# A change to a kernel

A Trainium2 kernel in raw Bass. Each change is traced through the code before it is run; then its result is given, and at the end why.

## The inputs

From the reference program:

~~~python
D_MODEL = 2048
BATCH = 1
SEQ = 128
DEPTH = 2
DEC_BATCH = 1
DEC_SEQ = 256
PAST_LEN = 128
GRID_W = 64
EXPAND = 2
E_MIX = EXPAND * D_MODEL
E_A = E_MIX // 2
E_B = E_MIX - E_A
HEAD_DIM = 128
N_HEADS_A = E_A // HEAD_DIM
NA_ROWS = 8
NA_COLS = 16
NA_QB = 16
NA_KS = NA_QB + NA_COLS
SHORT_CONV = 3
E_C = E_MIX
CONF_CONV = 31
N_EVEN = (DEPTH + 1) // 2
N_ODD = DEPTH // 2
ALPHA = (2.0 * DEPTH) ** 0.25
BETA = (8.0 * DEPTH) ** -0.25
LN_EPS = 1e-5
NEG_BIG = -1e30
kernel_name = "hybrid_natten_shortconv_conformer_dit_step"
_drawn_inputs = setup_inputs
def setup_inputs(seed: int = 0) -> dict:
    key = jax.random.key(seed)
    ks = jax.random.split(key, 24)
    f32 = jnp.float32
    nrm = lambda k, s: jax.random.normal(k, s, f32)
    return {
        "x_prompt": nrm(ks[0], (BATCH, SEQ, D_MODEL)),
        "x_sample": nrm(ks[1], (DEC_BATCH, DEC_SEQ, D_MODEL)),
        "cache_k": nrm(ks[2], (DEC_BATCH, N_EVEN, PAST_LEN, N_HEADS_A, HEAD_DIM)),
        "cache_v": nrm(ks[3], (DEC_BATCH, N_EVEN, PAST_LEN, N_HEADS_A, HEAD_DIM)),
        "c": nrm(ks[4], (DEC_BATCH, D_MODEL)),
        "c_ctx": nrm(ks[5], (D_MODEL,)),
        "w_ada": nrm(ks[6], (DEPTH, D_MODEL, 3 * D_MODEL)) * D_MODEL ** -0.5,
        "b_ada": nrm(ks[7], (DEPTH, 3 * D_MODEL)) * 0.01,
        "ln_g": 1.0 + 0.01 * nrm(ks[8], (DEPTH, D_MODEL)),
        "ln_b": 0.01 * nrm(ks[9], (DEPTH, D_MODEL)),
        "w_in_even": nrm(ks[10], (N_EVEN, D_MODEL, 4 * E_A + 4 * E_B)) * D_MODEL ** -0.5,
        "conv_short_w": nrm(ks[11], (N_EVEN, SHORT_CONV, E_B)) * SHORT_CONV ** -0.5,
        "rpb": 0.02 * nrm(ks[12], (N_EVEN, N_HEADS_A, 2 * NA_ROWS - 1, 2 * NA_COLS - 1)),
        "w_out_even": nrm(ks[13], (N_EVEN, E_MIX, D_MODEL)) * (E_MIX ** -0.5) * BETA,
        "w_in_odd": nrm(ks[14], (N_ODD, D_MODEL, 3 * E_C)) * D_MODEL ** -0.5,
        "conv_conf_w": nrm(ks[15], (N_ODD, CONF_CONV, E_C)) * CONF_CONV ** -0.5,
        "conv_conf_b": 0.01 * nrm(ks[16], (N_ODD, E_C)),
        "ln_conf_g": 1.0 + 0.01 * nrm(ks[17], (N_ODD, E_C)),
        "ln_conf_b": 0.01 * nrm(ks[18], (N_ODD, E_C)),
        "w_out_odd": nrm(ks[19], (N_ODD, E_C, D_MODEL)) * (E_C ** -0.5) * BETA,
    }
def setup_inputs(seed=0):
    import zlib
    import numpy as np
    out = dict(_drawn_inputs(seed))
    spreads = {}
    factors = {'cache_k': 4.48,
     'cache_v': 4.059,
     'b_ada': 5.251,
     'ln_g': 12.908,
     'ln_b': 12.911,
     'rpb': 200.0,
     'conv_conf_b': 23.292,
     'ln_conf_g': 200.0,
     'ln_conf_b': 200.0}
    for name, (base, spread) in spreads.items():
        noise = np.random.default_rng([zlib.crc32(name.encode()), seed]).standard_normal(out[name].shape)
        drawn = base * np.exp(spread * noise) if base else spread * noise
        out[name] = __import__('jax').numpy.asarray(drawn.astype(out[name].dtype))
    for name, factor in factors.items():
        out[name] = (out[name] * factor).astype(out[name].dtype)
    return out
~~~

## The kernel

This version passes the check below. Parts that the changes do not touch are left out, as marked.

~~~python
from contextlib import ExitStack
import concourse.bass as bass
from concourse import mybir
ALU = mybir.AluOpType
ACT = mybir.ActivationFunctionType
AX_X = mybir.AxisListType.X
F32 = mybir.dt.float32
F32R = mybir.dt.float32r
ds = bass.ds
P = 128
D = 2048
KD = D // P
TC, TL = 128, 256
T = TC + TL
E_MIX = 4096
KE = E_MIX // P
HEADS = 16
GRID_W = 64
# ... lines 19 to 22 left out
RPB_R, RPB_C = 2 * NA_ROWS - 1, 2 * NA_COLS - 1
SCALE = float(P) ** -0.5
TAPS = 31
HALO = TAPS // 2
ALPHA = 4.0 ** 0.25
LN_EPS = 1e-5
SLAB_K = 8
RING = 4
# ... lines 31 to 38 left out
class Phase:
    def __init__(self, before, bodies, order, first=0):
        self.bodies, self.order = bodies, order
# ... lines 42 to 44 left out
        self.nraw, self.nw, self.na = len(order), len(self.weights), len(self.maps)
# ... lines 46 to 59 left out
    def w(self, i, k):
        return self.w0 + k + i * self.nw
# ... lines 62 to 65 left out
    def bank(self, i, s):
        n = self.strip0 + s
        return n % RING, n // RING + 1 + i * (self.nstrips // RING)
    def low(self, i, k):
        return k % 2, self.w0 // 2 + k // 2 + i * (self.nw // 2) + 1 + RING // 2
# ... lines 71 to 75 left out
CHUNK = 4 * P
# ... lines 77 to 90 left out
EVEN = Phase(FIRST, HEADS, _order, first=1)
# ... lines 92 to 103 left out
    first = len(ODD_STRIPS)
# ... lines 105 to 107 left out
RAMP = [(k, t) for t in range(6) for k in range(3)] + [(0, 6), (0, 7)] + [(k, t) for t in (6, 7) for k in (1, 2)]
# ... lines 109 to 120 left out
ODD = Phase(OUT0, 1, _order)
ODD_STRIP = {name: s for s, name in enumerate(ODD_STRIPS)}
ODD_LAST = [ODD.weights.index((s, 1)) for s in range(ODD.nstrips)]
PAIRS_ODD = ODD.nw // 2
NORM_FROM = ODD_TAIL // 2 + 5
NORM = {NORM_FROM + n: range(4 * n, 4 * n + 4) for n in range(KE // 4)}
SPLIT = {PAIRS_ODD - 2 + n: range(4 * n, 4 * n + 4) for n in range(KE // 4)}
def odd_ready(n):
    return [(s, name) for s, name in enumerate(ODD_STRIPS) if ODD_LAST[s] in (2 * n - 2, 2 * n - 1)]
OUT1 = Phase(ODD, 4, OUT_SLABS)
EVEN_SECTIONS = [2, 1, 0, 3, 5, 6, 4, 7]
V_, K_, Q_, GA_, CG_, XIN_, BG_, GB_ = range(8)
ADDED = {}
# ... lines 134 to 146 stand in the diff
    def enter(self, i, per):
        self.base += self.k
        self.i, self.per, self.k = i, per, 0
    def leave(self, bodies):
        assert self.k == self.per, (self.k, self.per)
        self.base += self.per * bodies
# ... lines 153 to 156 left out
def program(nc, xT, w_ada, w_in_even, w_out_even, w_in_odd, w_out_odd, params, conf_w, rpb,
            cache_k, cache_v, mask, ident, yT, new_k, new_v):
    ctx = ExitStack()
    with ctx:
        sb = lambda name, shape, dt=F32: nc.alloc_sbuf_tensor(name, [P] + shape, dt)
        sem = lambda name: ctx.enter_context(nc.semaphore(name))
# ... lines 163 to 169 left out
        h_hi = placed("h_hi", [KD, T], F32R, at)
        h_lo = placed("h_lo", [KD, T], F32R, at + KD * T * 4)
        o_hi = placed("o_hi", [KE, T], F32R, at)
        at, _ = arena("mixed", KE * T * 4)
        o = placed("o", [KE, T], F32, at)
        o_lo = placed("o_lo", [KE, T], F32R, at)
        maps = [placed(f"map{m}", [2, CHUNK], F32, at + m * 8 * CHUNK) for m in range(MAP_RING)]
        raw = [sb(f"raw{s}", [SLAB_K, P]) for s in range(RING)]
        raw_flat = [r[:].rearrange("p t n -> p (t n)") for r in raw]
        w_hi = [sb(f"w_hi{s}", [SLAB_K, P], F32R) for s in range(RING)]
        w_lo = [sb(f"w_lo{s}", [SLAB_K, P], F32R) for s in range(RING)]
        par = sb("par", [N_PARAMS])
        cond = sb("cond", [KD, 32])
        mod = sb("mod", [6, KD, 2])
        mod_next = sb("mod_next", [2, KD, 2])
        eyes = sb("eye", [P + 2])
        eye, pick = eyes[:, 0:P], eyes[:, P:P + 2]
        ones = sb("ones", [P])
        at, _ = arena("blocks", 4 * T * 4)
        full = [placed(f"full{e}", [T], F32, at + e * T * 4) for e in range(2)]
        pivot = placed("pivot", [T], F32, at + 2 * T * 4)
        energy = placed("energy", [T], F32, at + 3 * T * 4)
        at, _ = arena("sums", 4 * T * 4)
# ... lines 193 to 198 stand in the diff
        def scratch(name, shape):
            nonlocal at
            n = 4
            for k in shape:
                n *= k
            t = placed(name, shape, F32, at)
# ... lines 205 to 220 left out
        PADW = T + 3 * HALO
# ... lines 222 to 228 left out
        bank = [nc.alloc_psum_tensor(f"bank{b}", [P, 512], F32) for b in range(8)]
        STRIP = bank[0:4]
        B_V, B_S0, B_S1, B_MISC = 4, 5, 6, 7
        acc = [bank[b][:, 0:PADW - 2 * HALO] for b in (B_V, B_MISC)]
        mean_bank, rstd_bank = bank[B_V][:, 0:T], bank[B_MISC][:, 0:T]
# ... lines 234 to 238 left out
        def par_of(name):
            a, b = PARAMS[name]
            return par[:, a:b]
        raw_landed = [sem(f"raw_landed{s}") for s in range(RING)]
        slots_found = sem("slots_found")
        map_landed = [sem(f"map_landed{m}") for m in range(MAP_RING)]
        map_used = sem("map_used")
        hi_ready = sem("hi_ready")
        lo_ready = [sem("lo_ready_even"), sem("lo_ready_odd")]
        slab_used = sem("slab_used")
        ada_used = sem("ada_used")
        bank_free = [sem(f"bank_free{s}") for s in range(RING)]
        x_landed = [sem(f"x_landed{j}") for j in range(GROUPS)]
        eye_landed, params_landed = sem("eye_landed"), sem("params_landed")
        cond_cleared = sem("cond_cleared")
        conf_w_landed = sem("conf_w_landed")
        cond_ready = sem("cond_ready")
        rows_out, turned, mod_ready = sem("rows_out"), sem("turned"), sem("mod_ready")
        gates_stored, gates_landed = [sem(f"gates_stored{e}") for e in range(2)], [sem(f"gates_landed{e}") for e in range(4)]
        consts_ready = sem("consts_ready")
        dve_step = sem("dve_step")
        full_ready, top_ready = sem("full_ready"), sem("top_ready")
        h_ready = sem("h_ready")
        part_turned, part_summed = sem("part_turned"), sem("part_summed")
        att_T, att_S, att_PT, att_O = (sem(n) for n in ("att_T", "att_S", "att_PT", "att_O"))
        vk_ready, max_ready, exp_ready, recip_ready, p_ready, pt_ready = (
            sem(n) for n in ("vk_ready", "max_ready", "exp_ready", "recip_ready", "p_ready", "pt_ready"))
# ... lines 266 to 271 stand in the diff
        pool_centered = sem("pool_centered")
        mean_done, centered, squared, square_used, scaled, x_ready = (
            sem(n) for n in ("mean_done", "centered", "squared", "square_used", "scaled", "x_ready"))
        u_ready, pivot_ready, pivot_applied, energy_ready = (
# ... lines 276 to 281 stand in the diff
            eng.wait_ge(bank_free[b], value + 1)
        def low_half(eng, ph, i, k):
            slot, _ = ph.raw(i, "w", k)
            mine = ph.w(0, k) % RING
            eng.wait_ge(hi_ready, ph.w(i, k) + 1)
            eng.tensor_tensor(w_lo[mine][:], raw[slot][:], w_hi[mine][:].bitcast(F32), ALU.subtract)\
               .then_inc(lo_ready[k % 2], 1)
        block = ctx.enter_context(nc.Block())
        @block.sync
        def _(sp):
            sp.dma_start(par[:], params).then_inc(params_landed, 16)
            sp.dma_start(eyes[:], ident).then_inc(eye_landed, 16)
            for e in range(2):
                sp.sem_inc(lo_ready[e], RING // 2)
            sp.sem_inc(ada_used, RING)
            def load(ph, i, r, src):
                slot = (ph.raw0 + r) % RING
                kind, k = ph.previous(r)
                if kind == "w":
                    odd, value = ph.low(i, k)
                    sp.wait_ge(lo_ready[odd], value)
                else:
                    sp.wait_ge(ada_used, ph.a(i, k) + 1 + RING)
                sp.sem_inc(slots_found, 1)
                sp.dma_start(raw_flat[slot][:, 0:src.shape[1]], src).then_inc(raw_landed[slot], 16)
# ... lines 307 to 316 left out
            def load_map(n):
                j, a, q = MAPS[n]
                if n >= MAP_RING:
                    sp.wait_ge(map_used, n - MAP_RING + 1)
# ... lines 321 to 328 left out
            with sp.Fori(1, EVEN.bodies) as i:
                for r in range(EVEN.nraw):
                    load_even(i, r)
            for i in range(OUT0.bodies):
                for r, (kind, s, q) in enumerate(OUT0.order):
# ... lines 334 to 336 left out
                        part_q, t = divmod(4 * i + q, 2)
                        load(OUT0, i, r, w_ada[2 * GROUPS + LATE_CHUNK, part_q][:, t * CHUNK:(t + 1) * CHUNK])
            for i in range(ODD.bodies):
                for r, (_, s, _) in enumerate(ODD.order):
                    kind, c = ODD_STRIPS[s]
                    load(ODD, i, r, slab_of(ODD, r, w_in_odd, c + "abg".index(kind) * KE))
# ... lines 343 to 350 stand in the diff
        @block.tensor
        def _(pe):
            for b in range(RING):
                pe.sem_inc(bank_free[b], 1)
            pe.sem_inc(mod_ready, 1)
            def slab(ph, i, k, hi, lo, blocks_ready=None, t0=0, t1=SLAB_K):
                s, q = ph.weights[k]
                b, value = ph.bank(i, s)
                out = STRIP[b][:, 0:T]
                slot = ph.w(0, k) % RING
                odd, ready = ph.low(i, k)
                if t0 == 0:
                    if q == 0:
                        pe.wait_ge(bank_free[b], value)
                    pe.wait_ge(lo_ready[odd], ready)
                for t in range(t0, t1):
                    kk = q * SLAB_K + t
                    last = q == ph.parts - 1 and t == SLAB_K - 1
                    if blocks_ready:
                        pe.wait_ge(blocks_ready[0], blocks_ready[1] + kk + 1)
                    pe.matmul(out, w_hi[slot][:, t, :], hi[:, kk, :], start=(kk == 0), stop=False)
                    pe.matmul(out, w_hi[slot][:, t, :], lo[:, kk, :], start=False, stop=False)
                    mm = pe.matmul(out, w_lo[slot][:, t, :], hi[:, kk, :], start=False, stop=last)
                if t1 == SLAB_K:
                    mm.then_inc(slab_used, 1)
            def map_slots(j, a, q):
# ... lines 377 to 381 left out
                for g in range(4):
                    kk, n = 2 * q + g, first + g // 2
                    mm = pe.matmul(bank[B_S1 + a][32 * g:32 * g + 32, 0:CHUNK], cond[:, kk, :],
                                   maps[n % MAP_RING][:, g % 2, :], start=(q == 0), stop=(q == PARTS - 2))
                    if g % 2:
                        mm.then_inc(map_used, 1)
            def turn_rows(j, a):
                pe.wait_ge(rows_out, 2 * j + a + 1)
                pe.wait_ge(mod_ready, j + 1)
                for b in range(4):
                    n = 2 * (4 * a + b)
                    mm = pe.matmul(bank[B_S0][:, n:n + 2], rows[:, a, b * P:(b + 1) * P], pick, start=True, stop=True)
                mm.then_inc(turned, 1)
# ... lines 395 to 425 left out
            def even_head(i, first):
# ... lines 427 to 452 left out
                for k in range(2 * BG_, 2 * BG_ + 3):
                    slab(EVEN, i, k, h_hi, h_lo)
                pe.wait_ge(p_ready, i + 1)
                for j in range(3):
                    for qt in range(2):
                        n = 2 * j + qt
                        pe.transpose(bank[B_S0 + n // 4][:, n % 4 * P:(n % 4 + 1) * P],
                                     prob[:, qt * 3 * P + j * P:qt * 3 * P + (j + 1) * P], eye)
                pe.transpose(bank[B_S1][:, 2 * P:3 * P], prob[:, 6 * P:7 * P], eye).then_inc(att_PT, 1)
                slab(EVEN, i, 2 * BG_ + 3, h_hi, h_lo)
# ... lines 463 to 465 left out
                for j, v in enumerate((vk[:, 1, :], vk[:, 2, :], cv[:])):
                    mm = pe.matmul(bank[B_V][:, TC:T], v, probT[:, 2 * j:2 * j + 2, :].rearrange("p a b -> p (a b)"),
                                   start=(j == 0), stop=(j == 2))
                mm.then_inc(att_O, 1)
            even_head(0, True)
            with pe.Fori(1, EVEN.bodies) as i:
                even_head(i, False)
            def pivot_sum(tile):
# ... lines 474 to 491 stand in the diff
                pe.wait_ge(energy_ready, CLEARED[call] + CALLS[call])
                pe.matmul(bank[B_S0][:, 0:T], ones[:], energy[:], start=True, stop=False)
            def last_blocks(call, src, tiles, blocks, ready, count):
                for t in tiles:
                    pe.wait_ge(ready, count + t + 1)
                    mm = pe.matmul(bank[B_S1][:, 0:T], ones[:], src[:, t, :], start=False, stop=(t == blocks - 1))
                    if t == blocks - 1:
                        mm.then_inc(mean_done, 1)
                    pe.wait_ge(squared, BEFORE[call] + t + 1)
                    pe.wait_ge(square_used, BEFORE[call] + t)
                    pe.matmul(bank[B_S0][:, 0:T], ones[:], square[t % 2][:], start=False, stop=(t == blocks - 1))\
                      .then_inc(square_used, 1)
# ... lines 504 to 510 stand in the diff
                if k == 12:
                    pe.wait_ge(u_ready, 1)
                    pivot_sum(o[:, 0, :])
                if k == ODD_TAIL + 6:
                    gathered(1)
                    last_blocks(1, o, (KE - 2, KE - 1), KE, u_ready, 0)
            out_projection(OUT1, 1)
        @block.scalar
        def _(act):
# ... lines 520 to 523 left out
            def high_half(ph, i, k):
                slot, turn = ph.raw(i, "w", k)
                mine = ph.w(0, k) % RING
                act.wait_ge(raw_landed[slot], 16 * (turn + 1))
                act.wait_ge(slab_used, ph.w(i, k) + 1)
                act.activation(w_hi[mine][:], raw[slot][:], ACT.Copy).then_inc(hi_ready, 1)
# ... lines 530 to 536 left out
            for t in range(KD):
                act.wait_ge(full_ready, t + 1)
                act.activation(h_hi[:, t, :], full[t % 2][:], ACT.Copy).then_inc(top_ready, 1)
# ... lines 540 to 546 left out
            def last_gate(i):
                act.wait_ge(slab_used, EVEN.used(i, GB_))
                act.activation(sgb[:], STRIP[GB_ % RING][:, 0:T], ACT.Silu).then_inc(bank_free[GB_ % RING], 1)
            def even_head(i, first):
                def strip_out(s, to, func):
                    act.wait_ge(slab_used, EVEN.used(i, s))
                    act.activation(to, STRIP[s % RING][:, 0:T], func).then_inc(bank_free[s % RING], 1)
# ... lines 554 to 597 left out
            for k in range(4):
                act.activation(o_hi[:, k, :], o[:, k, :], ACT.Copy).then_inc(osplit_top, 1)
            last_gate(HEADS - 1)
            for k in range(4, SLAB_K):
                act.activation(o_hi[:, k, :], o[:, k, :], ACT.Copy).then_inc(osplit_top, 1)
            def out_projection(ph, layer):
                def advance(n):
                    k = n - 2
                    if SLAB_K <= k < KE:
                        if k == SLAB_K:
                            act.wait_ge(head_done, HEADS + 1)
                            act.wait_ge(slab_used, ph.w0 + RING)
                        act.activation(o_hi[:, k, :], o[:, k, :], ACT.Copy).then_inc(osplit_top, 1)
                def body(i, first, last):
                    for pair in range(8):
# ... lines 613 to 615 left out
                        if not (last and pair == 7):
                            split_high(ph, i, pair + 1)
                        if first and layer:
                            odd_step(PAIRS_ODD + pair)
                        elif first:
                            for n in STEPS_OF.get(pair, ()):
# ... lines 622 to 627 stand in the diff
                    body(i, i == 0, bool(layer) and i == ph.bodies - 1)
            def square_of(call, t, src, ready, count):
                act.wait_ge(ready, count + t + 1)
# ... lines 631 to 646 stand in the diff
                               bias=mod_next[:, 1, t, 1:2], scale=mod_next[:, 0, t, 1:2]).then_inc(full_ready, 1)
                act.wait_ge(full_ready, KD + t + 1)
                act.activation(h_hi[:, t, :], made[t % 3], ACT.Copy).then_inc(top_ready, 1)
                if t in (10, 11):
                    high_half(ODD, 0, t - 6)
            for e in range(2):
                act.sem_inc(gates_stored[e], 16)
            def gate_out(s, c):
                act.wait_ge(slab_used, ODD.used(0, s))
                act.wait_ge(gates_stored[c % 2], 16 * (c // 2 + 1))
                b, _ = ODD.bank(0, s)
                act.activation(sg[c % 2][:], STRIP[b][:, 0:T], ACT.Silu).then_inc(bank_free[b], 1)
                evicted(act, ODD, 0, s)
                act.dma_start(gates[c], sg[c % 2][:]).then_inc(gates_stored[c % 2], 16)
            def sigmoid_out(s, c):
                act.wait_ge(slab_used, ODD.used(0, s))
                if c >= 2:
                    evicted(act, ODD, 0, ODD_STRIP["a", c - 2])
                b, _ = ODD.bank(0, s)
                act.activation(sig[c % 2][:], STRIP[b][:, 0:T], ACT.Sigmoid).then_inc(bank_free[b], 1)
# ... lines 667 to 671 left out
            def odd_step(n):
                for k in SPLIT.get(n, ()):
                    act.wait_ge(mixed_ready, k + 1)
                    if k == 0:
                        act.wait_ge(slab_used, ODD.w(0, ODD.nw - 5) + 1 + RING)
                    if k == KD // 2:
                        act.wait_ge(slab_used, OUT1.w0 + RING)
                    act.activation(o_hi[:, k, :], o[:, k, :], ACT.Copy).then_inc(osplit_top, 1)
# ... lines 680 to 685 left out
            for n in range(PAIRS_ODD):
# ... lines 687 to 691 left out
                if n > 1:
                    split_high(ODD, 0, n + 1)
# ... lines 694 to 700 left out
                    elif kind == "b" and c > 3:
                        square_of(1, c - 2, o, u_ready, 0)
                if n == ODD_TAIL // 2 + 2:
                    square_of(1, KE - 2, o, u_ready, 0)
                if n == ODD_TAIL // 2 + 3:
                    square_of(1, KE - 1, o, u_ready, 0)
# ... lines 707 to 718 stand in the diff
        def _(dve):
            steps = Steps()
            def step(ins):
                ins.then_inc(dve_step, 1)
                dve.wait_ge(dve_step, steps.passed())
            def alternate(ins, chains=2, starts=False):
# ... lines 725 to 730 left out
            def modulate(layer, t):
                if t >= 2:
                    dve.wait_ge(h_ready, layer * KD + t - 1)
                for c, (a, b) in enumerate(((0, TC), (TC, T))):
                    ins = dve.tensor_scalar(full[t % 2][:, a:b], x[:, t, a:b],
                                            mod[:, 3 * layer + 1, t, c:c + 1], mod[:, 3 * layer, t, c:c + 1],
                                            ALU.mult, ALU.add)
                ins.then_inc(full_ready, 1)
            def input_low(layer, t):
                dve.wait_ge(top_ready, layer * KD + t + 1)
# ... lines 741 to 743 left out
                dve.tensor_tensor(h_lo[:, t, :], made[t % 3] if layer else full[t % 2][:], h_hi[:, t, :].bitcast(F32),
                                  ALU.subtract).then_inc(h_ready, 1)
# ... lines 746 to 756 left out
            dve.memset(ones[:], 1.0).then_inc(consts_ready, 1)
            dve.wait_ge(params_landed, 16)
            def row_out(j, a):
# ... lines 760 to 762 left out
                dve.tensor_copy(rows[:, a, :], bank[B_S1 + a][:, 0:CHUNK]).then_inc(rows_out, 1)
            def finish(j):
                dve.wait_ge(turned, 2 * j + 2)
                for a in range(2):
# ... lines 767 to 769 left out
                    ins = dve.scalar_tensor_tensor(mod[:, a, 4 * j:4 * j + 4, :], got, float(a), bb, ALU.add, ALU.add)
# ... lines 771 to 780 left out
            def even_head(i, first):
# ... lines 782 to 784 left out
                def map_ahead():
                    k = left.pop(0)
                    slot, turn = EVEN.raw(i, "a", k)
                    dve.wait_ge(raw_landed[slot], 16 * (turn + 1))
                    for t in range(2):
                        for c in range(2):
                            w, by = raw_flat[slot][:, t * CHUNK:(t + 1) * CHUNK], cond[:, 2 * k + t, c:c + 1]
                            to = part[:, c, :]
                            if k == t == 0:
                                ins = dve.tensor_scalar(to, w, by, None, ALU.mult)
                            else:
                                ins = dve.scalar_tensor_tensor(to, w, by, to, ALU.mult, ALU.add)
# ... lines 797 to 831 left out
                ins = dve.tensor_tensor(cx[:, 2 + TC:2 + T], STRIP[XIN_ % RING][:, TC:T], mix[:, TC:T], ALU.mult)
# ... lines 833 to 835 left out
                for tap in range(3):
                    wt = par_of("short_w")[:, ds(i + tap * KD, 1)]
                    for a, b, z in ((0, TC, 0), (TC, T, 1)):
                        src, dst = cx[:, a + z + tap:b + z + tap], mix[:, a:b]
                        if tap == 0:
                            ins = dve.tensor_scalar(dst, src, wt, None, ALU.mult)
                        else:
                            ins = dve.scalar_tensor_tensor(dst, src, wt, dst, ALU.mult, ALU.add)
# ... lines 844 to 858 left out
                ins = dve.tensor_tensor(mix, mix, STRIP[BG_ % RING][:, 0:T], ALU.mult)
# ... lines 860 to 902 left out
            def out_projection(ph, layer):
# ... lines 904 to 907 left out
                def body(i, first, last):
                    for pair in range(8):
# ... lines 910 to 927 left out
                        if i == 1 and pair == 2:
                            dve.wait_ge(pivot_ready, 2 * layer + 1)
                            step(dve.tensor_scalar(bank[B_S0][:, 0:T], bank[B_S1][:, 0:T], 1.0 / P, None, ALU.mult))
                            for t in range(4):
                                dve.wait_ge(z_added, 4 * layer + t + 1)
                                dve.tensor_tensor(x[:, t, :], x[:, t, :], bank[B_S0][:, 0:T], ALU.subtract)\
                                   .then_inc(z_ready, 1)
                        if i == 1 and pair in (3, 4, 5):
                            for t in range(4 * pair - 8, 4 * pair - 4):
                                if layer:
                                    dve.wait_ge(x_ready, t + 1)
                                dve.scalar_tensor_tensor(x[:, t, :], x[:, t, :], ALPHA, bank[B_S0][:, 0:T],
                                                         ALU.mult, ALU.subtract).then_inc(x_scaled, 1)
                        for s in {6: (0, 1), 7: (2, 3)}.get(pair, ()):
# ... lines 942 to 944 left out
                            for c, (a, b) in reversed(tuple(enumerate(((0, TC), (TC, T))))):
                                g = mod[:, 3 * layer + 2, t, c:c + 1]
                                ins = dve.scalar_tensor_tensor(x[:, t, a:b], STRIP[s][:, a:b], g, x[:, t, a:b],
# ... lines 948 to 951 left out
                            else:
                                ins.then_inc(z_ready, 1)
                                dve.wait_ge(z_ready, KD * layer + t + 1)
                            dve.sem_inc(bank_free[s], 1)
# ... lines 956 to 959 left out
            def late_product(i, m):
                slot, turn = OUT0.raw(i, "a", m)
                dve.wait_ge(raw_landed[slot], 16 * (turn + 1))
                for c in range(2):
                    w, by, to = raw_flat[slot][:, 0:CHUNK], cond[:, 4 * i + m, c:c + 1], part_late[:, c, :]
                    if i == m == 0:
                        ins = dve.tensor_scalar(to, w, by, None, ALU.mult)
                    else:
                        ins = dve.scalar_tensor_tensor(to, w, by, to, ALU.mult, ALU.add)
                ins.then_inc(ada_used, 1)
                dve.wait_ge(ada_used, OUT0.a(i, m) + 1 + RING)
            def sum_late():
                dve.wait_ge(part_turned, LATE_CHUNK + 1)
                for h, b in enumerate((B_V, B_MISC)):
                    at0 = LATE_CHUNK * 8 + 4 * KD + 4 * h
                    ins = dve.tensor_reduce(mod_flat[:, at0:at0 + 4],
                                            bank[b][:, 0:4 * P].rearrange("p (a b) -> p a b", a=4), AX_X, ALU.add)
                step(ins)
                ada_bias((5, 6))
            def next_modulation():
                g, b = (par_of(n)[:, 0:KD].rearrange("p (t c) -> p t c", c=1).to_broadcast([P, KD, 2])
                        for n in ("ln_g", "ln_b"))
                step(dve.tensor_tensor(mod_next[:, 0, :, :], mod[:, 4, :, :], g, ALU.mult))
                step(dve.tensor_tensor(mod_next[:, 1, :, :], mod[:, 4, :, :], b, ALU.mult))
                step(dve.tensor_tensor(mod_next[:, 1, :, :], mod_next[:, 1, :, :], mod[:, 3, :, :], ALU.add))
            def moments(call, width, mean=None):
                dve.wait_ge(mean_done, call + 1)
                dve.tensor_scalar(pivot[:], bank[B_S1][:, 0:T], 1.0 / width, None, ALU.mult).then_inc(mean_known, 1)
                dve.wait_ge(mean_known, call + 1)
                step(dve.scalar_tensor_tensor(rstd[:], bank[B_S1][:, 0:T], 1.0 / width, pivot[:], ALU.mult, ALU.mult))
                if mean is not None:
                    step(dve.tensor_copy(mean, pivot[:]))
# ... lines 992 to 1012 stand in the diff
                    dve.tensor_scalar(made[t % 3][:, 0:TC], x[:, t, 0:TC], mod_next[:, 0, t, 0:1],
                                      mod_next[:, 1, t, 0:1], ALU.mult, ALU.add).then_inc(context_ready, 1)
                    if t >= 2:
                        input_low(1, t - 2)
                    if t == 12:
                        odd, ready = ODD.low(0, 2)
                        dve.wait_ge(lo_ready[odd], ready)
                        low_half(dve, ODD, 0, 4)
# ... lines 1021 to 1042 stand in the diff
                step(dve.memset(acc[e], 0.0))
            dve.wait_ge(conf_w_landed, 16)
            def conv_tap(e, c, tap):
                src = up[e][:, tap:tap + PADW - 2 * HALO]
                wt = cw[:, ds(c, 1), tap:tap + 1].rearrange("p a b -> p (a b)")
                a = acc[tap % 2]
                if tap == 0:
                    ins = dve.tensor_scalar(a, src, wt, par_of("conf_b")[:, ds(c, 1)], ALU.mult, ALU.add)
                elif tap == 1:
                    for a0, b0, z in ((0, TC, 0), (TC, T, HALO)):
                        ins = dve.scalar_tensor_tensor(a[:, a0 + z:b0 + z], src[:, a0 + z:b0 + z], wt, pivot[:, a0:b0],
                                                       ALU.mult, ALU.subtract)
                elif tap < TAPS - 1:
                    ins = dve.scalar_tensor_tensor(a, src, wt, a, ALU.mult, ALU.add)
# ... lines 1057 to 1059 left out
                to = o[:, ds(c, 1), :].rearrange("p a b -> p (a b)")
                for a0, b0, z in ((0, TC, 0), (TC, T, HALO)):
                    ins = dve.scalar_tensor_tensor(to[:, a0:b0], src[:, a0 + z:b0 + z], wt, a[:, a0 + z:b0 + z],
                                                   ALU.mult, ALU.add)
                step(ins)
                for a0, b0, z in ((0, TC, 0), (TC, T, HALO)):
                    ins = dve.tensor_tensor(to[:, a0:b0], to[:, a0:b0], acc[1][:, a0 + z:b0 + z], ALU.add)
                ins.then_inc(u_ready, 1)
                dve.wait_ge(u_ready, c + 1)
            def product(c):
                s = ODD_STRIP["a", c]
                dve.wait_ge(slab_used, ODD.used(0, s))
# ... lines 1072 to 1075 left out
                dve.tensor_tensor(u[:, 2 * HALO + TC:2 * HALO + T], STRIP[b][:, TC:T], sig[c % 2][:, TC:T], ALU.mult)\
                   .then_inc(bank_free[b], 1)
                evicted(dve, ODD, 0, s)
            product(0)
            for c in range(KE):
                for tap in range(TAPS):
                    conv_tap(c % 2, c, tap)
                if c == 1:
                    dve.wait_ge(pivot_ready, 2)
                    step(dve.tensor_scalar(pivot[:], bank[B_S1][:, 0:T], 1.0 / P, None, ALU.mult))
                    for t in range(2):
                        ins = dve.tensor_tensor(o[:, t, :], o[:, t, :], pivot[:], ALU.subtract)
                    ins.then_inc(pivot_applied, 1)
                if c < KE - 1:
                    product(c + 1)
            moments(1, E_MIX, mean_bank)
            dve.wait_ge(rstd_ready, 2)
            odd, ready = ODD.low(0, 2 * NORM_FROM)
            dve.wait_ge(lo_ready[odd], ready)
            for n in range(NORM_FROM, PAIRS_ODD):
# ... lines 1096 to 1102 stand in the diff
            pool.memset(cond[:], 0.0).then_inc(cond_cleared, 1)
            pool.sem_inc(kt_free, 1)
            def skew_of(first, last, dr0, dr1):
                at = first * RPB_R * RPB_C + (dr0 + NA_ROWS - ROWS) * RPB_C + NA_COLS - GRID_W
                src = bass.AP(rpb.tensor, at, [[RPB_R * RPB_C, last - first], [RPB_C, dr1 - dr0], [0, GRID_W],
                                               [1, SKEW_W - 1]])
                pool.dma_start(skew[first:last, dr0:dr1, :, 0:SKEW_W - 1], src).then_inc(skewed, 16)
            pool.wait_ge(h_ready, KD // 4)
# ... lines 1111 to 1114 left out
            def bias_of(i):
# ... lines 1116 to 1123 left out
                pool.tensor_tensor(bias[:], bias[:], msk[:], ALU.add).then_inc(bias_ready, 1)
# ... lines 1125 to 1133 left out
            pool.wait_ge(h_ready, KD)
# ... lines 1135 to 1143 left out
            def add_with_square(call, t, src, ready, count):
                pool.wait_ge(ready, count + t + 1)
                pool.wait_ge(total_ready, CLEARED[call] + t)
                pool.tensor_tensor(total[:], total[:], src[:, t, :], ALU.add).then_inc(total_ready, 1)
                pool.wait_ge(squared, BEFORE[call] + t + 1)
                pool.wait_ge(energy_ready, CLEARED[call] + t)
                pool.tensor_tensor(energy[:], energy[:], square[t % 2][:], ALU.add).then_inc(energy_ready, 1)
                pool.wait_ge(energy_ready, CLEARED[call] + t + 1)
                pool.sem_inc(square_used, 1)
            def clear_sums(call, width):
                if call:
                    pool.wait_ge(mean_done, call)
                    pool.wait_ge(square_used, BEFORE[call])
                pool.memset(total[:], 0.0).then_inc(total_ready, 1)
                pool.memset(energy[:], LN_EPS * width / P).then_inc(energy_ready, 1)
            def odd_step(n):
                for k in NORM.get(n, ()):
                    pool.wait_ge(gates_landed[k % 4], 16 * (k // 4 + 1))
                    pool.wait_ge(us_ready, k + 1)
                    pool.tensor_tensor(o[:, k, :], o[:, k, :], lg[k % 4][:], ALU.mult).then_inc(mixed_ready, 1)
            def out_projection(ph, layer):
                def body(i, first, last):
                    for pair in range(8):
                        ends = i == ph.bodies - 1 and pair == 7
# ... lines 1168 to 1171 left out
                        for t in ADDED.get((i, pair), ()):
                            if t < POOLED:
                                add_with_square(2 * layer, t, x, z_ready, KD * layer)
                        if ends and not last:
# ... lines 1176 to 1183 left out
            odd, ready = ODD.low(0, 0)
            pool.wait_ge(lo_ready[odd], ready)
            low_half(pool, ODD, 0, 2)
            pool.wait_ge(mean_known, 1)
            for t in range(2, KD):
                pool.tensor_tensor(x[:, t, :], x[:, t, :], pivot[:], ALU.subtract).then_inc(pool_centered, 1)
# ... lines 1190 to 1193 left out
            odd, ready = ODD.low(0, 4)
            pool.wait_ge(lo_ready[odd], ready)
# ... lines 1196 to 1223 left out
def kernel(**inputs):
# ... lines 1225 to 1238 left out
    cond = np.stack([a["c_ctx"], a["c"][0]], axis=0)
# ... lines 1240 to 1265 left out
~~~

## The check

Each version is built for the chip and then run in the instruction-level simulator with its race detector on. The run must end, and the outputs must be finite and agree with the reference within bounds. A version can fail by a data race, a semaphore race, a deadlock, NaN or inf, wrong values, a read of memory that it has not written, or a refusal by the build. The simulator fills memory that was never written with NaN and refuses most reads of bytes that still belong to an earlier tile.

## Change 1, to the kernel above

~~~diff
--- before.py
+++ after.py
@@ -134,13 +134,15 @@
 for _t in range(KD):
     _body, _pair = (1, 3 + _t) if _t < 4 else (_t // 4 + 1, 1 + _t % 4) if _t < KD - 4 else (3, 6 + (_t > KD - 4))
     ADDED.setdefault((_body, _pair), []).append(_t)
-POOLED = KD - 2
+POOLED = KD - 1
 CALLS = (POOLED, KE - 2, POOLED)
 BEFORE = (0, KD, KD + KE)
 CLEARED = (1, 2 + POOLED, 3 + POOLED + KE - 2)
 CENTERED_BY_DVE = (0, 2, 4, 6, 8, 10)
 CENTERED_BY_POOL = tuple(t for t in range(KD) if t not in CENTERED_BY_DVE)
-LAST_ORDER = (0, 1, 2, 3, 4, 5, 6, 7, 8, 9, 10, 11, 12, 13, 14, 15)
+CENTERED_EARLY = (0,)
+AFFINE_BY_DVE = (6, 11, 15)
+AFFINE_BY_ACT = tuple(t for t in range(KD) if t not in AFFINE_BY_DVE)
 class Steps:
     def __init__(self):
         self.base, self.k, self.i, self.per = 0, 0, 0, 0
@@ -193,6 +195,7 @@
         total = placed("total", [T], F32, at)
         rstd = placed("rstd", [T], F32, at + T * 4)
         square = [placed(f"square{e}", [T], F32, at + (2 + e) * T * 4) for e in range(2)]
+        mean_col, square_col, var_col, rstd_col = (rstd[:, 4 * n:4 * n + 3] for n in range(4))
         part = placed("part", [2, CHUNK], F32, at)
         at, _ = arena("mixer_scratch", SCRATCH)
         base = at
@@ -266,6 +269,7 @@
         head_done = sem("head_done")
         skewed, bias_landed, cache_landed, bias_ready = (
             sem(n) for n in ("skewed", "bias_landed", "cache_landed", "bias_ready"))
+        affine_done = sem("affine_done")
         kv_stored, kt_free, y_stored = sem("kv_stored"), sem("kt_free"), sem("y_stored")
         osplit_top, osplit_ready = sem("osplit_top"), sem("osplit_ready")
         z_added, z_ready, x_scaled, total_ready = (sem(n) for n in ("z_added", "z_ready", "x_scaled", "total_ready"))
@@ -276,6 +280,8 @@
             sem(n) for n in ("u_ready", "pivot_ready", "pivot_applied", "energy_ready"))
         mean_taken, mean_known, context_ready = sem("mean_taken"), sem("mean_known"), sem("context_ready")
         inv_var_ready, rstd_ready = sem("inv_var_ready"), sem("rstd_ready")
+        sums_ready, mean_col_ready, mean_spread, rstd_spread = (
+            sem(n) for n in ("sums_ready", "mean_col_ready", "mean_spread", "rstd_spread"))
         un_ready, us_ready, mixed_ready = (sem(n) for n in ("un_ready", "us_ready", "mixed_ready"))
         def evicted(eng, ph, i, s):
             b, value = ph.bank(i, s)
@@ -343,8 +349,11 @@
             with sp.Fori(0, OUT1.bodies) as i:
                 for r, (_, s, _) in enumerate(OUT1.order):
                     load(OUT1, i, r, slab_of(OUT1, r, w_out_odd, i * 4 + s))
-            for n, t in enumerate(LAST_ORDER):
-                sp.wait_ge(x_ready, KD + n + 1)
+            for t in range(KD):
+                if t in AFFINE_BY_DVE:
+                    sp.wait_ge(affine_done, AFFINE_BY_DVE.index(t) + 1)
+                else:
+                    sp.wait_ge(x_ready, KD + AFFINE_BY_ACT.index(t) + 1)
                 sp.dma_start(yT[:, t, :], x[:, t, :]).then_inc(y_stored, 16)
             sp.wait_ge(y_stored, 16 * KD)
             sp.wait_ge(kv_stored, 32 * HEADS)
@@ -474,18 +483,37 @@
                 pe.matmul(bank[B_S1][:, 0:T], ones[:], tile, start=True, stop=True).then_inc(pivot_ready, 1)
             def out_projection(ph, layer):
                 for i in range(ph.bodies):
-                    for k in range(ph.nw if i < ph.bodies - 1 else ph.nw - 1):
+                    for k in range(ph.nw):
                         slab(ph, i, k, o_hi, o_lo, (osplit_ready, KE * layer) if i == 0 and k % 4 == 0 else None)
                         if i == 1 and k == 2:
                             pe.wait_ge(z_added, 4 * layer + 1)
                             pivot_sum(x[:, 0, :])
                         if not layer and i == ph.bodies - 1 and k == 11:
                             turn_late()
-                slab(ph, ph.bodies - 1, ph.nw - 1, o_hi, o_lo, None, 0, SLAB_K // 2)
-                gathered(2 * layer)
-                last_blocks(2 * layer, x, (KD - 2,), KD, z_ready, KD * layer)
-                slab(ph, ph.bodies - 1, ph.nw - 1, o_hi, o_lo, None, SLAB_K // 2, SLAB_K)
-                last_blocks(2 * layer, x, (KD - 1,), KD, z_ready, KD * layer)
+                token_moments(2 * layer, x, KD * layer)
+            def token_columns(b, src, first, last):
+                for n in range(T // P):
+                    mm = pe.matmul(bank[b][:, T + n:T + n + 1], src[:, n * P:(n + 1) * P], ones[:, 0:1],
+                                   start=(first and n == 0), stop=(last and n == T // P - 1))
+                return mm
+            def spread(b, column):
+                for n in range(T // P):
+                    ins = pe.transpose(bank[b][:, n * P:(n + 1) * P], column[:, n:n + 1].to_broadcast([P, P]), eye)
+                return ins
+            def token_moments(call, src, count):
+                pe.wait_ge(total_ready, CLEARED[call] + CALLS[call])
+                token_columns(B_S1, total, True, False)
+                pe.wait_ge(energy_ready, CLEARED[call] + CALLS[call])
+                token_columns(B_S0, energy, True, False)
+                pe.wait_ge(z_ready, count + KD)
+                token_columns(B_S1, src[:, KD - 1, :], False, True).then_inc(sums_ready, 1)
+                pe.wait_ge(squared, BEFORE[call] + KD)
+                pe.wait_ge(square_used, BEFORE[call] + KD - 1)
+                token_columns(B_S0, square[(KD - 1) % 2], False, True).then_inc(square_used, 1)
+                pe.wait_ge(mean_col_ready, call // 2 + 1)
+                spread(B_S1, mean_col).then_inc(mean_spread, 1)
+                pe.wait_ge(rstd_ready, call + 1)
+                spread(B_S0, rstd_col).then_inc(rstd_spread, 1)
             def gathered(call):
                 pe.wait_ge(total_ready, CLEARED[call] + CALLS[call])
                 pe.matmul(bank[B_S1][:, 0:T], ones[:], total[:], start=True, stop=False)
@@ -504,7 +532,22 @@
             out_projection(OUT0, 0)
             def ahead(k, t):
                 slab(ODD, 0, k, h_hi, h_lo, (h_ready, KD) if k in (0, 3) else None, t, t + 1)
-            for k, t in RAMP:
+            HIGH_FIRST = 3
+            for t in range(HIGH_FIRST):
+                pe.wait_ge(top_ready, KD + t + 1)
+                for k in range(3):
+                    if not t:
+                        odd, ready = ODD.low(0, k)
+                        pe.wait_ge(bank_free[ODD.bank(0, k)[0]], ODD.bank(0, k)[1])
+                        pe.wait_ge(lo_ready[odd], ready)
+                    slot, out = ODD.w(0, k) % RING, STRIP[ODD.bank(0, k)[0]][:, 0:T]
+                    pe.matmul(out, w_hi[slot][:, t, :], h_hi[:, t, :], start=(t == 0), stop=False)
+                    pe.matmul(out, w_lo[slot][:, t, :], h_hi[:, t, :], start=False, stop=False)
+                pe.wait_ge(h_ready, KD + t + 1)
+                for k in range(3):
+                    slot, out = ODD.w(0, k) % RING, STRIP[ODD.bank(0, k)[0]][:, 0:T]
+                    pe.matmul(out, w_hi[slot][:, t, :], h_lo[:, t, :], start=False, stop=False)
+            for k, t in RAMP[3 * HIGH_FIRST:]:
                 ahead(k, t)
             for k in range(6, ODD.nw):
                 slab(ODD, 0, k, h_hi, h_lo)
@@ -622,6 +665,8 @@
                                 advance(n)
                         for t in ADDED.get((i, pair), ()):
                             square_of(2 * layer, t, x, z_ready, KD * layer)
+                            if t == KD - 2:
+                                act.activation(rstd[:, T - 1:T], ones[:, 0:1], ACT.Sqrt)
                 for n in () if layer else STEPS_OF[-1]:
                     advance(n)
                 for i in range(ph.bodies):
@@ -631,16 +676,15 @@
                 if BEFORE[call] + t >= 2:
                     act.wait_ge(square_used, BEFORE[call] + t - 1)
                 act.activation(square[t % 2][:], src[:, t, :], ACT.Square).then_inc(squared, 1)
-            def root(call, to):
+            def root(call, to, inverse):
                 act.wait_ge(inv_var_ready, call + 1)
-                act.activation(to, rstd[:], ACT.Sqrt).then_inc(rstd_ready, 1)
+                act.activation(to, inverse, ACT.Sqrt).then_inc(rstd_ready, 1)
             def affine(layer, t):
                 g, b = (par_of(n)[:, layer * KD + t:layer * KD + t + 1] for n in ("ln_g", "ln_b"))
                 act.activation(x[:, t, :], x[:, t, :], ACT.Identity, bias=b, scale=g).then_inc(x_ready, 1)
             out_projection(OUT0, 0)
+            root(0, rstd_col, var_col)
             split_high(ODD, 0, 1)
-            act.activation(cond[:, 0, 0:1], ones[:, 0:1], ACT.Sqrt)
-            root(0, bank[B_S0][:, 0:T])
             for t in range(KD):
                 act.wait_ge(context_ready, t + 1)
                 act.activation(made[t % 3][:, TC:T], x[:, t, TC:T], ACT.Identity,
@@ -707,12 +751,11 @@
                 if n == NORM_FROM - 1:
                     for k in range(4):
                         gate_in(k)
-                    root(1, rstd_bank)
+                    root(1, rstd_bank, rstd[:])
                 odd_step(n)
             out_projection(OUT1, 1)
-            act.activation(cond[:, 0, 0:1], ones[:, 0:1], ACT.Sqrt)
-            root(2, bank[B_S0][:, 0:T])
-            for t in LAST_ORDER:
+            root(2, rstd_col, var_col)
+            for t in AFFINE_BY_ACT:
                 act.wait_ge(scaled, KD + t + 1)
                 affine(1, t)
         @block.vector
@@ -992,21 +1035,34 @@
                 dve.wait_ge(square_used, BEFORE[call] + (KE if call == 1 else KD))
                 step(dve.scalar_tensor_tensor(rstd[:], bank[B_S0][:, 0:T], 1.0 / width, rstd[:], ALU.mult, ALU.subtract))
                 dve.reciprocal(rstd[:], rstd[:]).then_inc(inv_var_ready, 1)
+            def token_moments(call):
+                dve.wait_ge(sums_ready, call // 2 + 1)
+                dve.tensor_scalar(mean_col, bank[B_S1][:, T:T + 3], 1.0 / D, None, ALU.mult).then_inc(mean_col_ready, 1)
+                dve.wait_ge(mean_col_ready, call // 2 + 1)
+                step(dve.tensor_tensor(square_col, mean_col, mean_col, ALU.mult))
+                dve.wait_ge(square_used, BEFORE[call] + KD)
+                step(dve.scalar_tensor_tensor(var_col, bank[B_S0][:, T:T + 3], 1.0 / D, square_col,
+                                              ALU.mult, ALU.subtract))
+                dve.reciprocal(var_col, var_col).then_inc(inv_var_ready, 1)
+                dve.wait_ge(mean_spread, call // 2 + 1)
+            def mean_to_pool():
+                dve.tensor_copy(pivot[:], bank[B_S1][:, 0:T]).then_inc(mean_known, 1)
             def center(t):
-                dve.scalar_tensor_tensor(x[:, t, :], bank[B_S1][:, 0:T], -1.0 / D, x[:, t, :],
-                                         ALU.mult, ALU.add).then_inc(centered, 1)
+                dve.tensor_tensor(x[:, t, :], x[:, t, :], bank[B_S1][:, 0:T], ALU.subtract).then_inc(centered, 1)
             def scale(t):
                 dve.tensor_tensor(x[:, t, :], x[:, t, :], bank[B_S0][:, 0:T], ALU.mult).then_inc(scaled, 1)
             def normalise_input():
-                for t in range(2):
-                    center(t)
-                dve.wait_ge(rstd_ready, 1)
+                center(0)
+                mean_to_pool()
+                dve.wait_ge(rstd_spread, 1)
                 for t in range(KD):
                     if t < 2:
                         dve.wait_ge(centered, t + 1)
                     else:
                         dve.wait_ge(pool_centered, t - 1)
                     scale(t)
+                    if t == 0:
+                        center(1)
                     dve.wait_ge(scaled, t + 1)
                     if t >= 3:
                         dve.wait_ge(h_ready, KD + t - 2)
@@ -1021,22 +1077,29 @@
                 input_low(1, KD - 2)
                 input_low(1, KD - 1)
             def normalise_output():
-                center(0)
-                center(2)
-                dve.wait_ge(rstd_ready, 3)
+                mean_to_pool()
+                for t in CENTERED_EARLY:
+                    center(t)
+                dve.wait_ge(rstd_spread, 2)
                 for t in range(KD):
                     if t in CENTERED_BY_DVE:
                         dve.wait_ge(centered, 2 + CENTERED_BY_DVE.index(t) + 1)
                     else:
                         dve.wait_ge(pool_centered, KD - 2 + CENTERED_BY_POOL.index(t) + 1)
                     scale(t)
-                    if t + 4 in CENTERED_BY_DVE:
+                    if t + 4 in CENTERED_BY_DVE and t + 4 not in CENTERED_EARLY:
                         center(t + 4)
+                    for done in (t - 1,) if t < KD - 1 else (t - 1, t):
+                        if done in AFFINE_BY_DVE:
+                            dve.wait_ge(scaled, KD + done + 1)
+                            g, b = (par_of(n)[:, KD + done:KD + done + 1] for n in ("ln_g", "ln_b"))
+                            dve.tensor_scalar(x[:, done, :], x[:, done, :], g, b, ALU.mult, ALU.add)\
+                               .then_inc(affine_done, 1)
             out_projection(OUT0, 0)
             dve.wait_ge(kv_stored, 32 * HEADS)
             for e in range(2):
                 step(dve.memset(up[e][:], 0.0))
-            moments(0, D)
+            token_moments(0)
             normalise_input()
             step(dve.memset(pivot[:], 0.0))
             for e in range(2):
@@ -1096,7 +1159,7 @@
                 split_low(ODD, 0, n + 1)
                 odd_step(n)
             out_projection(OUT1, 1)
-            moments(2, D)
+            token_moments(2)
             normalise_output()
         @block.gpsimd
         def _(pool):
~~~

### Trace

1. Hunks in order.
   - Constants: `POOLED` goes from 14 to 15. `CALLS` and `CLEARED` follow, and the affine split lists appear.
   - SBUF: four three-column views `mean_col, square_col, var_col, rstd_col` of `rstd`.
   - Semaphores: `affine_done`, `sums_ready`, `mean_col_ready`, `mean_spread`, `rstd_spread`.
   - Sync: the store of `yT` waits on `affine_done` or `x_ready`.
   - PE: `out_projection` drops `gathered(2 * layer)` and both `last_blocks(2 * layer, ...)` calls. `token_moments` uses columns T..T+2 of `B_S0` and `B_S1`, then transposes into columns 0:T. The ramp starts high-first.
   - ACT: a dummy Sqrt into `rstd[:, T - 1:T]`, and `root` takes its source as an argument.
   - DVE: `token_moments` replaces `moments(0, D)` and `moments(2, D)`. `center`, `mean_to_pool` and some affines change.
   - Pool has no hunk.

2. Constants. With `KD` = 16, `CALLS` is (15, 30, 15) and `CLEARED` is (1, 17, 48). `total_ready` takes one increment per clear and one per add. Call 0 runs 1 to 16, call 1 clears at 17 and reaches 47, and call 2 clears at 48 and reaches 63. PE waits for CLEARED + CALLS: 16, 47 and 63. The counts agree, provided each clear runs.

3. `square_used` in call 0. Pool increments for t = 0..14, giving 15. PE waits `BEFORE[call] + KD - 1` = 15 and then adds one, giving 16. DVE waits 16. ACT's square for t = 15 waits for 14, so `square[1]` from t = 13 is free. That sequence is consistent.

4. The column sums. `token_columns` uses `src[:, n*P:(n+1)*P]` as a 128x128 stationary operand and `ones[:, 0:1]` as the moving one. The result is one token per partition in columns 384, 385 and 386, inside the 512 of the bank. Does a second open group harm it? By the Trainium skill's page on PSUM, `first_mm` clears the written bits of the whole bank. Only n == 0 of the first call has start, so columns 385 and 386 find clear bits and overwrite, and later calls accumulate. Only one group is open in each bank, so the sums stand.

5. The spread. `pe.transpose(..., column[:, n:n + 1].to_broadcast([P, P]), eye)` gives out[m, j] = column[j] on every partition. It writes `B_S1` columns 0:T after `mean_col_ready`, when DVE has read 384..386. The `B_S0` spread waits `rstd_ready`, which ACT raises after `inv_var_ready`, itself after DVE's read of `B_S0`. While DVE reads `B_S1` in `center(0)` and `mean_to_pool`, PE writes `B_S0`: different banks. No collision there.

6. Bytes of `rstd`. DVE writes columns 0..10, ACT writes 12..14 and 383. The dummy Sqrt follows ACT's wait on `z_ready` for t = 14, so earlier DVE work is behind it, and it touches no column of the small views. Epsilon still comes from `pool.memset(energy[:], LN_EPS * width / P)`, so the variance is E/D minus the squared mean, with epsilon included.

7. `mean_known`. `mean_to_pool` adds one in `normalise_input` (1), `moments(1, ...)` adds one and waits 2, and `normalise_output` brings 3. Pool's `wait_ge(mean_known, 1)` is met. It now also follows DVE's wait on all 16 `square_used`, so ACT's square of `x[:, 15, :]` precedes Pool's centring of it.

8. The removed block: which signals went with it? `last_blocks` holds `if t == blocks - 1: mm.then_inc(mean_done, 1)`. Before, it ran to its last block three times, for calls 0, 1 and 2, so `mean_done` reached 1, 2, 3. After the diff the only remaining caller is `last_blocks(1, o, (KE - 2, KE - 1), KE, u_ready, 0)`. `token_moments` on PE increments `sums_ready` instead. Thus `mean_done` ends at 1, raised only by call 1.

9. Who still waits on `mean_done`? Two printed pieces, both untouched:
   - `clear_sums`: `if call: pool.wait_ge(mean_done, call)`, so 1 for call 1 and 2 for call 2.
   - `moments`: `dve.wait_ge(mean_done, call + 1)`, and `moments(1, E_MIX, mean_bank)` is still called, so it waits for 2.

   Could an unseen line raise it once more? In the passing code `moments(0, D)` needs 1 and takes it as the signal that call 0's sum matmul is done. The three `last_blocks` calls supply precisely 1, 2, 3, and an extra early increment would have made those waits pass too soon. The diff adds no increment of `mean_done` anywhere. The question stays open in no useful way: the count is short by one.

10. Run through call 1. Call 1's `clear_sums(1, ...)` call itself is in left-out lines, but `CLEARED[1]` = 17 counts its increment and the function's body is printed. Pool waits `mean_done` >= 1. The increment comes from PE in `last_blocks(1, ...)`, after `gathered(1)`, which waits `total_ready` >= 47. Those adds come from Pool after the clear. Pool waits on PE and PE waits on Pool: a cycle. ACT's later gate and sigmoid work never frees banks.

11. Without the clear's placement the end is the same. DVE reaches `moments(1, ...)` and waits `mean_done` >= 2. PE's only increment brings it to 1, and the next PE phase, `out_projection(OUT1, 1)`, never raises it. DVE's split of later weights and all OUT1 output come after that wait, so the run cannot finish.

12. Remaining places, briefly. The high-first ramp takes t = 0..2 for k = 0..2: `bank_free` and `lo_ready` are waited at t = 0, `top_ready` before the high products and `h_ready` before the low one. `RAMP[9:]` then starts at t = 3, so `slab` skips its t0 == 0 waits, which the new loop made. The affine split has 3 on DVE and 13 on ACT. The store indexes each list, and DVE's affine for t = 15 comes after `scale(15)`. These close.

13. Weighing. The sums, banks and aliases of the new moment code hold by the lines quoted. The missing `mean_done` increments are certain on every schedule. They are met first in the second phase, where Pool's clear waits for a signal that PE raises only after Pool's adds. The forecast is a hang, before any output is stored.

Verdict before the run: it deadlocks (chance of passing: 4 in 100).

### Result

The version deadlocked.

~~~text
DeadlockException: Deadlock detected!
simulate(): machine quiescent with 40 timeline(s) still parked — deadlock:
  core 0 I-11677: parked on SemWait { wait: SyncWait { sync_type: semaphore, id: 102, ant_name: Some("raw_landed2"), wait_mode: sem_ge_imm, wait_value: Some(1872), wait_reg: None }, receive_overhead_ns: 4 }
  core 0 I-14221: parked on SemWait { wait: SyncWait { sync_type: semaphore, id: 121, ant_name: Some("slab_used"), wait_mode: sem_ge_imm, wait_value: Some(333), wait_reg: None }, receive_overhead_ns: 11 }
  core 0 I-17207: parked on SemWait { wait: SyncWait { sync_type: semaphore, id: 178, ant_name: Some("mean_done"), wait_mode: sem_ge_imm, wait_value: Some(1), wait_reg: None }, receive_overhead_ns: 8 }
  core 0 I-4579: parked on SemWait { wait: SyncWait { sync_type: semaphore, id: 119, ant_name: Some("lo_ready_even"), wait_mode: sem_ge_imm, wait_value: Some(166), wait_reg: None }, receive_overhead_ns: 29 }
  core 0 I-4592: parked on DeviceAcqu
~~~

## Trying a fix

Steps 8 to 10 found this fault: the printed wait on `mean_done` for 1 (I-17207) is Pool's in `clear_sums(1, ...)`. The message is cut afterwards. A repair must restore counts 1, 2, 3; raising `mean_done` in `token_moments` also serves step 11's wait.

~~~diff
--- before.py
+++ after.py
@@ -281,6 +281,6 @@
         mean_taken, mean_known, context_ready = sem("mean_taken"), sem("mean_known"), sem("context_ready")
         inv_var_ready, rstd_ready = sem("inv_var_ready"), sem("rstd_ready")
-        sums_ready, mean_col_ready, mean_spread, rstd_spread = (
-            sem(n) for n in ("sums_ready", "mean_col_ready", "mean_spread", "rstd_spread"))
+        mean_col_ready, mean_spread, rstd_spread = (
+            sem(n) for n in ("mean_col_ready", "mean_spread", "rstd_spread"))
         un_ready, us_ready, mixed_ready = (sem(n) for n in ("un_ready", "us_ready", "mixed_ready"))
         def evicted(eng, ph, i, s):
@@ -507,5 +507,5 @@
                 token_columns(B_S0, energy, True, False)
                 pe.wait_ge(z_ready, count + KD)
-                token_columns(B_S1, src[:, KD - 1, :], False, True).then_inc(sums_ready, 1)
+                token_columns(B_S1, src[:, KD - 1, :], False, True).then_inc(mean_done, 1)
                 pe.wait_ge(squared, BEFORE[call] + KD)
                 pe.wait_ge(square_used, BEFORE[call] + KD - 1)
@@ -1037,5 +1037,5 @@
                 dve.reciprocal(rstd[:], rstd[:]).then_inc(inv_var_ready, 1)
             def token_moments(call):
-                dve.wait_ge(sums_ready, call // 2 + 1)
+                dve.wait_ge(mean_done, call + 1)
                 dve.tensor_scalar(mean_col, bank[B_S1][:, T:T + 3], 1.0 / D, None, ALU.mult).then_inc(mean_col_ready, 1)
                 dve.wait_ge(mean_col_ready, call // 2 + 1)
~~~

PE raises `mean_done` to 1 after call 0's column sums, to 2 in `last_blocks(1, ...)` and to 3 in call 2, so both clears and `moments(1, ...)` find their counts. Each increment follows PE's reads of `total`, and later increments are ordered behind earlier ones. The remaining risk is a fault that the hang hid: the second phase, the shared bytes of `rstd`, and the output affines have not yet run to the end. Chance of passing: 77 in 100.

The patched version deadlocked.

~~~text
DeadlockException: Deadlock detected!
simulate(): machine quiescent with 17 timeline(s) still parked — deadlock:
  core 0 I-13067: parked on SemWait { wait: SyncWait { sync_type: semaphore, id: 182, ant_name: Some("scaled"), wait_mode: sem_ge_imm, wait_value: Some(27), wait_reg: None }, receive_overhead_ns: 8 }
  core 0 I-13069: parked on DeviceAcquire { device: Engine { engine: Activation, component: WAIT_STAGE }, role: OTHER, parts: DeviceParts { mask: 65535, mode: 0 } }
  core 0 I-13071: parked on DeviceAcquire { device: Engine { engine: Activation, component: WAIT_STAGE }, role: OTHER, parts: DeviceParts { mask: 65535, mode: 0 } }
  core 0 I-13073: parked on DeviceAcquire { device: Engine { engine: Activation, component: WAIT_STAGE }, role: OTHER, parts: DeviceParts { mask: 65535, mode: 0 } }
[cut]
~~~

### A second try, on top of the first

The first fault is gone; another that it hid now shows. ACT waits in `affine(1, t)`'s loop for `scaled` at 27 = KD + t + 1, so t = 10; the message is cut before any DVE line. DVE must have stopped before `scale(10)`, where it waits `centered` for 2 + 5 + 1 = 8. `normalise_input` gives 2. `CENTERED_EARLY = (0,)` gives one, and the loop's `t + 4` reaches only 4, 6, 8 and 10, giving four: 7 in all. Block 2 is never centred, yet later counts let `scale(2)` pass uncentred. The change's `CENTERED_EARLY = (0,)` set this off, since the old code centred 0 and 2 first. A repair must centre block 2 before its scale; naming it in that tuple does so and keeps the index order that the waits assume.

~~~diff
--- before.py
+++ after.py
@@ -141,5 +141,5 @@
 CENTERED_BY_DVE = (0, 2, 4, 6, 8, 10)
 CENTERED_BY_POOL = tuple(t for t in range(KD) if t not in CENTERED_BY_DVE)
-CENTERED_EARLY = (0,)
+CENTERED_EARLY = (0, 2)
 AFFINE_BY_DVE = (6, 11, 15)
 AFFINE_BY_ACT = tuple(t for t in range(KD) if t not in AFFINE_BY_DVE)
~~~

The centring order becomes 0, 2, 4, 6, 8, 10, so `centered` passes 3 to 8 in the order of `CENTERED_BY_DVE`, and block 2 is centred before it is scaled. `scaled` can then reach 32, and `affine_done` reach 3. The run came as far as the last normalisation without a race report. Only the final blocks, their stores and the comparison of values remain untried, so a hidden fault has little room left. Chance of passing: 90 in 100.

The patched version passed the check.

The pass confirms that both faults are cured: the column sums of calls 0 and 2 raise `mean_done`, and block 2 is centred. The first try's "must restore counts 1, 2, 3" was too strict: the waits on `mean_done` could instead have been rewritten to counts that the remaining increments supply, or moved to another signal raised after the same reads. The new moments, spreads, high-first ramp and affine split stay; the name `sums_ready` goes, since `mean_done` does its work. The check took these hunks together, so none is proven alone, and the patched version was not run on a chip.

## Why change 1 failed

The rule comes from the code: a `wait_ge` passes only if enough increments can happen before it. Before the change, `last_blocks` ran to its last block for calls 0, 1 and 2, and those three increments served the waits of the second and third clears and of every `moments` call; the first clear has no such wait.

The second fault falls under the same rule, applied to a loop that looks ahead. A loop that centres block `t + 4` starts at 4, so the early tuple has to name every DVE block below 4. Before the change, `center(0)` and `center(2)` did that.

A chip would hang too, since nothing would raise the semaphore; the Trainium skill's page "Debugging Trainium Hangs" lists unsatisfiable waits as a cause.

The trace in hindsight. The forecast of a hang was right, and steps 8 to 10 decided it. Recounted, 16, 47, 63 and 15, 16 hold.

Step 13 is false in "before any output is stored": DVE's `dve.wait_ge(kv_stored, 32 * HEADS)` stands before `token_moments(0)`, so the key and value stores finish before the second phase; only `yT` is missing.

Step 10 rested on a left-out `clear_sums(1, ...)` call, inferred from `CLEARED[1]` = 17; the parked wait for 1 supports it. Step 11's wait for 2 was never shown failing by itself, but the first try's run went past it once the count was restored.

The trace missed the second fault. Step 1 names `center` among the changed pieces but not the tuple `CENTERED_EARLY`, and steps 12 and 13 pass over it. So the "Remaining places" of step 12 were not all of them, and its "These close" does not hold for the output affines: `scale(10)` and the later scales that they wait for were never reached. Step 6 is false in "DVE writes columns 0..10" if it is read for the whole of `rstd`'s use, since `moments(1, ...)` still writes every column of `rstd`; of the new views DVE writes 0..2, 4..6 and 8..10. The tuple has no part in the wait on `mean_done`, and the first hang hid its fault until the first try. The patched version keeps the column sums, spreads and high-first ramp, so what the trace concluded of them stands under this check.

To carry over. When a change removes a block that raises a semaphore, count the increments left and compare them with every remaining wait on it, including absolute values in functions on other engines that the diff does not touch. Count a look-ahead loop in the same way: list the blocks that it reaches and those that must be done before it.
